# A change to a kernel

A Trainium2 kernel in raw Bass. Each change is traced through the code before it is run; then its result is given, and at the end why.

## The inputs

From the reference program:

~~~python
D_MODEL = 1024
BATCH = 1
SEQ = 128
DEPTH = 1
DEC_BATCH = 1
DEC_SEQ = 1024
PAST_LEN = 128
F32 = jnp.float32
GRID_W = 64
EPS = 1e-6
NEG = -1e30
M_HEADS = 4
M_WIDTH = D_MODEL // 2
M_DH = M_WIDTH // M_HEADS
M_CHUNK = 64
A_HEADS = 8
A_KV = 2
A_REP = A_HEADS // A_KV
A_DH = (D_MODEL // 2) // A_HEADS
WINDOW = 128
BLOCK = 128
ROPE_BASE = 10000.0
IN_SIZES = (M_WIDTH, M_WIDTH, M_WIDTH, M_WIDTH, 4 * M_HEADS, A_HEADS * A_DH, A_KV * A_DH, A_KV * A_DH)
IN_COLS = 4 * M_WIDTH + 4 * M_HEADS + (A_HEADS + 2 * A_KV) * A_DH
N_KEYS = 128
N_EXPERTS = N_KEYS * N_KEYS
P_HEADS = 8
P_DKEY = 256
P_HALF = P_DKEY // 2
P_TOPK = 16
P_TOKBLK = 128
kernel_name = 'hybrid_mlstm_swa_peer_diffusion_step'
_drawn_inputs = setup_inputs
def setup_inputs(seed: int = 0) -> dict:
    key = jax.random.key(seed)
    ks = jax.random.split(key, 28)
    def nrm(k, shape, s=1.0):
        return (s * jax.random.normal(k, shape)).astype(F32)
    gate_base = jnp.tile(jnp.repeat(jnp.array([0.0, 3.0], F32), M_HEADS), 2)
    return {
        'x_prompt': nrm(ks[0], (BATCH, SEQ, D_MODEL)),
        'x_sample': nrm(ks[1], (DEC_BATCH, DEC_SEQ, D_MODEL)),
        'c': nrm(ks[2], (DEC_BATCH, D_MODEL)),
        'cache_attn_k': nrm(ks[3], (DEC_BATCH, DEPTH, PAST_LEN, A_KV, A_DH)),
        'cache_attn_v': nrm(ks[4], (DEC_BATCH, DEPTH, PAST_LEN, A_KV, A_DH)),
        'state_mlstm_C': nrm(ks[5], (DEC_BATCH, DEPTH, 2, M_HEADS, M_DH, M_DH)),
        'state_mlstm_n': nrm(ks[6], (DEC_BATCH, DEPTH, 2, M_HEADS, M_DH)),
        'state_mlstm_m': nrm(ks[7], (DEC_BATCH, DEPTH, 2, M_HEADS)),
        'c_ctx': nrm(ks[8], (D_MODEL,)),
        'w_ada': nrm(ks[9], (DEPTH, D_MODEL, 6 * D_MODEL), D_MODEL ** -0.5),
        'b_ada': nrm(ks[10], (DEPTH, 6 * D_MODEL), 0.01),
        'norm1_g': 1.0 + nrm(ks[11], (DEPTH, D_MODEL), 0.05),
        'norm2_g': 1.0 + nrm(ks[12], (DEPTH, D_MODEL), 0.05),
        'w_in': nrm(ks[13], (DEPTH, D_MODEL, IN_COLS), D_MODEL ** -0.5),
        'b_gates': gate_base + nrm(ks[14], (DEPTH, 4 * M_HEADS), 0.5),
        'mh_norm_g': 1.0 + nrm(ks[15], (DEPTH, M_WIDTH), 0.05),
        'q_norm_g': 1.0 + nrm(ks[16], (DEPTH, A_DH), 0.05),
        'k_norm_g': 1.0 + nrm(ks[17], (DEPTH, A_DH), 0.05),
        'sink_logits': nrm(ks[18], (DEPTH, A_HEADS)),
        'w_out': nrm(ks[19], (DEPTH, D_MODEL, D_MODEL), D_MODEL ** -0.5),
        'peer_w_q': nrm(ks[20], (DEPTH, D_MODEL, P_HEADS * P_DKEY), D_MODEL ** -0.5),
        'peer_sub_a': nrm(ks[21], (DEPTH, N_KEYS, P_HALF), P_HALF ** -0.5),
        'peer_sub_b': nrm(ks[22], (DEPTH, N_KEYS, P_HALF), P_HALF ** -0.5),
        'peer_u': nrm(ks[23], (DEPTH, N_EXPERTS, D_MODEL), D_MODEL ** -0.5),
        'peer_v': nrm(ks[24], (DEPTH, N_EXPERTS, D_MODEL), P_HEADS ** -0.5),
    }
def setup_inputs(seed=0):
    import zlib
    import numpy as np
    out = dict(_drawn_inputs(seed))
    spreads = {}
    factors = {'state_mlstm_C': 5.638,
     'state_mlstm_n': 8.0,
     'state_mlstm_m': 8.0,
     'mh_norm_g': 3.198,
     'q_norm_g': 7.988,
     'sink_logits': 44.354}
    for name, (base, spread) in spreads.items():
        noise = np.random.default_rng([zlib.crc32(name.encode()), seed]).standard_normal(out[name].shape)
        drawn = base * np.exp(spread * noise) if base else spread * noise
        out[name] = __import__('jax').numpy.asarray(drawn.astype(out[name].dtype))
    for name, factor in factors.items():
        out[name] = (out[name] * factor).astype(out[name].dtype)
    return out
~~~

## The kernel

This version passes the check below. Parts that the changes do not touch are left out, as marked.

~~~python
from contextlib import ExitStack
from itertools import chain
import numpy as np
import concourse.bass as bass
from concourse import mybir
ALU = mybir.AluOpType
ACT = mybir.ActivationFunctionType
AX = mybir.AxisListType
F32 = mybir.dt.float32
U32 = mybir.dt.uint32
P = 128
D = 1024
KD = D // P
TILES = 9
COND = 2
MH, MW = 4, 512
AH, AKV, ADH = 8, 2, 64
QKH = AH + AKV
PH, TOPK = 8, 16
# ... lines 20 to 22 left out
ADA = 6 * D
# ... lines 24 to 26 left out
EPS = 1e-6
NEG = -1e30
C1 = P + 1
NC = 2
TOKS = P // NC
# ... lines 32 to 34 left out
class Count:
    def __init__(self, eng, sem, per=0, t=0, tick=None):
        self.eng, self.sem, self.base, self.k, self.tick = eng, sem, t * per, 0, tick
    def link(self, ins):
        self.k += 1
        ins.then_inc(self.sem, 1)
        self.eng.wait_ge(self.sem, self.base + self.k)
# ... lines 42 to 201 stand in the diff
    act.activation(g.soft[:], g.lf[:, bass.ds(t * P, P)], ACT.Abs).then_inc(g.s_soft, 1)
    act.wait_ge(g.s_soft, t * 3 + 1)
    act.activation(g.soft[:], g.soft[:], ACT.Exp, scale=-1.0).then_inc(g.s_soft, 1)
    act.wait_ge(g.s_soft, t * 3 + 2)
    act.activation(g.soft[:], g.soft[:], ACT.Ln, bias=1.0).then_inc(g.s_soft, 1)
def gate_rows(dve, g, t, c, both=None):
    cols = bass.ds(t * P, P)
# ... lines 209 to 226 left out
    if both is not None:
        both.link(dve.tensor_tensor_scan(g.mx[32:64, cols][:, ::-1], g.lf[32:64, cols][:, ::-1], g.li[32:64, cols][:, ::-1],
                                         g.mprev[32:64, 0:1], ALU.add, ALU.max))
        both.link(dve.tensor_tensor(g.cum[32:64, cols], g.cum[32:64, cols], g.mx[32:64, cols], ALU.subtract))
        dve.tensor_scalar(g.inter[32:64, cols], g.cum[32:64, cols], g.mprev[32:64, 0:1], None, ALU.add)
        dve.tensor_scalar(g.rows[1][64:64 + MH, cols], g.mx[32:32 + MH, cols], -1.0, None, ALU.mult)
        dve.tensor_scalar(g.rows[1][96:96 + MH, cols], g.rows[1][0:MH, cols], g.cum[32:32 + MH, 0:1], None, ALU.add)
        dve.tensor_scalar(g.rows[1][32:32 + MH, cols], g.cum[32:32 + MH, cols], g.mprev[32:32 + MH, 0:1], None, ALU.add)
# ... lines 235 to 240 stand in the diff
        def sem(name):
# ... lines 242 to 254 stand in the diff
        kv = sb("in_kv", [P, 3 * MW])
        q = sb("in_q", [P, MW])
        qkT = sb("in_qkT", [P, 2 * MW])
        aqT = sb("in_aqT", [P, 512])
        xTp = [psum("in_xT0"), psum("in_xT1")]
        zp = [psum(f"in_z{i}") for i in range(3)]
        qkTp = psum("in_qkTp")
# ... lines 262 to 268 stand in the diff
        s_hT0 = sem("in_hT_dve")
        s_hT1 = sem("in_hT_act")
        s_z = sem("in_z_done")
        s_zd = sem("in_z_out_dve")
        s_za = sem("in_z_out_act")
        s_mid = sem("in_dve_chain")
        s_rt_in = sem("in_meansq_done")
        s_rt = sem("in_sqrt_done")
# ... lines 277 to 281 left out
        s_attT = sem("in_attT_done")
        s_attTd = g.s_attTd
# ... lines 284 to 286 left out
        s_aqTe = sem("in_aqT_out")
# ... lines 288 to 294 stand in the diff
                sp.dma_start(g10[:], io.head_norm).then_inc(s_small, 16)
                sp.dma_start(bg[:], io.b_gates).then_inc(s_small, 16)
                def load_x(t):
# ... lines 298 to 310 stand in the diff
                    c = 1 if d == 0 else TILES - 1
                    sp.dma_start(g.mprev[32 * d:32 * d + MH, c:c + 1], io.m0[:, d:d + 1],
# ... lines 313 to 332 stand in the diff
                    src = heads[:, 0:QKH * ADH].rearrange("p (h s c) -> p h s c", s=2, c=ADH // 4)
                    dst = turned[:].rearrange("p (h s c) -> p h s c", s=2, c=ADH // 4)
# ... lines 335 to 346 stand in the diff
                def turn_x(t):
                    pe.wait_ge(s_xn, t + 1)
                    for k in range(KD):
                        mm = pe.transpose(xTp[k // 4][:, (k % 4) * P:(k % 4 + 1) * P], xn[:, k * P:(k + 1) * P], g.ident[:])
# ... lines 351 to 357 left out
                def tile(t, par, first=False, last=False):
                    pe.wait_ge(s_hT0, t + 1)
                    pe.wait_ge(s_hT1, t + 1)
                    for b, (c0, n) in enumerate(((C_A, 512), (C_R, REST), (C_Q, 512), (C_K, 512), (C_V, 512), (C_O, 512))):
                        if b >= 3 or not first:
                            if b < 2:
                                pe.wait_ge(s_za, t * 4 - 2 + b)
                            elif b == 2:
                                pe.wait_ge(s_za, t * 4)
                            elif b < 5:
                                pe.wait_ge(s_zd, t * 2 + (b - 2))
                            else:
                                pe.wait_ge(s_za, t * 4 + 1)
                        for k in range(KD):
# ... lines 372 to 378 stand in the diff
                                pe.wait_ge(s_qkTe, t * 2)
                            turn_head(t, 0)
                    pe.wait_ge(s_qkTe, t * 2 + 1)
                    turn_head(t, 1)
                    pe.wait_ge(s_att, t + 1)
                    if not first:
                        pe.wait_ge(s_aqTe, t)
                        pe.wait_ge(s_attTd, t)
                    for h in range(AH // 2):
# ... lines 388 to 400 stand in the diff
                    act.wait_ge(s_xT, t + 1)
                    for k in range(4, KD):
                        last = act.activation(hT[par][:, k, :], xTp[1][:, (k - 4) * P:(k - 3) * P], ACT.Identity,
                                              bias=g.shift[:, 0, k, cnd:cnd + 1], scale=g.scale[:, 0, k, cnd:cnd + 1])
                    last.then_inc(s_hT1, 1)
                def turned_head(t, i):
# ... lines 407 to 423 stand in the diff
                        act.wait_ge(s_aqT_out, t * 16)
                    act.wait_ge(s_z, t * 6 + 5)
                    act.activation(kv[:, MW:2 * MW], zp[1][:], ACT.Copy).then_inc(s_za, 1)
                    turned_head(t, 0)
                    act.wait_ge(s_z, t * 6 + 6)
                    act.activation(kv[:, 2 * MW:3 * MW], zp[2][:], ACT.Sigmoid).then_inc(s_za, 1)
                    turned_head(t, 1)
                    act.wait_ge(s_za, t * 4 + 4)
                    act.dma_start(g.kv_dram[t], kv[:]).then_inc(s_kv_out, 16)
                    act.wait_ge(s_qkTe, t * 2 + 2)
                    act.dma_start(g.qkT_dram[t], qkT[:]).then_inc(s_qkT_out, 16)
                    act.wait_ge(s_attT, t + 1)
# ... lines 436 to 448 stand in the diff
            @block.vector
            def _(dve):
                dve.wait_ge(s_small, 33)
# ... lines 452 to 457 left out
                for d in range(2):
                    last = dve.tensor_copy(g.sel[32 * d:32 * d + MH], g.ident[32 * d:32 * d + MH, 32 * d:32 * d + MH].unsqueeze(2)
# ... lines 460 to 462 left out
                def scaled(t, par, cnd):
                    dve.wait_ge(s_xT, t + 1)
                    for k in range(4):
                        last = dve.tensor_scalar(hT[par][:, k, :], xTp[0][:, k * P:(k + 1) * P], g.scale[:, 0, k, cnd:cnd + 1],
                                                 g.shift[:, 0, k, cnd:cnd + 1], ALU.mult, ALU.add)
                    last.then_inc(s_hT0, 1)
                def tile(t, par, first=False, seed=False, last=False):
# ... lines 470 to 475 left out
                    dve.tensor_copy(heads[:, 0:NQ].rearrange("p (r g d) -> p g r d", g=AKV, d=ADH),
                                    zp[0][:].rearrange("p (g r d) -> p g r d", g=AKV, d=ADH)).then_inc(s_zd, 1)
                    dve.wait_ge(s_z, t * 6 + 2)
                    dve.tensor_copy(heads[:, NQ:NQ + REST], zp[1][:, 0:REST]).then_inc(s_zd, 1)
# ... lines 480 to 493 stand in the diff
                        dve.wait_ge(g.s_new_kv, 1)
                    dve.wait_ge(s_swap, t + 1)
                    dve.wait_ge(s_trig, t * 16 + 16)
                    cos = trig[:, 0:ADH].unsqueeze(1).to_broadcast([P, QKH, ADH])
# ... lines 498 to 500 left out
                    c.link(dve.tensor_tensor(tv, tv, sin, ALU.mult))
                    dve.tensor_tensor(heads[:, 0:NK], heads[:, 0:NK], turned[:], ALU.add).then_inc(s_rope, 1)
                    dve.wait_ge(s_rope, t + 1)
                    dve.tensor_copy(g.av[:, t + 1, :], heads[:, NK:NK + AKV * ADH])
# ... lines 505 to 510 stand in the diff
                        gate_rows(dve, g, t - 1, Count(dve, s_gmid, GATE_LINKS, t - 1),
                                  Count(dve, s_pad, 7, 1) if seed else None)
                    dve.wait_ge(s_attT, t + 1)
# ... lines 514 to 526 stand in the diff
    PAIRS = SLOTS // NC
# ... lines 528 to 537 left out
    HALF = NSIDE // 2 * P
# ... lines 539 to 585 left out
    with ExitStack() as ctx:
        def sb(name, shape, dt=F32, **kw):
            return ctx.enter_context(nc.sbuf_tensor(name, shape, dt, **kw))
        def sem(name):
            return ctx.enter_context(nc.semaphore(name))
        def psum(name, shape=(P, 512)):
            return ctx.enter_context(nc.psum_tensor(name, list(shape), F32))
        def ml(name, shape, dt=F32):
            return g.state.enter_context(nc.sbuf_tensor(name, shape, dt))
# ... lines 595 to 598 left out
        cols = [ml(f"ml_cols{d}", [P, 5, MH]) for d in range(2)]
# ... lines 600 to 607 left out
        gate2 = sb("fx_gate2", [P, D])
# ... lines 609 to 621 left out
        ss = sb("rt_ss", [P, 1])
# ... lines 623 to 637 left out
        with ExitStack() as early:
            def esb(name, shape, dt=F32):
                return early.enter_context(nc.sbuf_tensor(name, shape, dt, side="right"))
# ... lines 641 to 664 left out
        acc = [psum(f"fx_acc{i}") for i in range(2)]
# ... lines 666 to 671 left out
        R = [x[:].rearrange("p (h n) -> p h n", n=256) for x in (acc[1], qP[0], qP[1])]
# ... lines 673 to 695 left out
        s_small = sem("fx_small_in")
        s_const = sem("fx_const_ready")
        s_wo = sem("at_w_out_in")
        s_wom = sem("at_w_out_scaled")
        s_g1 = sem("at_gate1_in")
        s_g2 = sem("fx_gate2_in")
# ... lines 702 to 705 left out
        s_x = sem("at_x_in")
# ... lines 707 to 725 left out
        s_xr = sem("rt_x1_in")
        s_sq = sem("rt_x1_squared")
        s_ms = sem("rt_x1_meansq")
        s_rt = sem("rt_x1_sqrt")
        s_rr = sem("rt_x1_rms_ready")
        s_xn = sem("rt_xn_ready")
# ... lines 732 to 760 left out
        with nc.Block() as block:
            @block.sync
            def _(sp):
# ... lines 764 to 780 left out
                def mixer(t):
                    for k in range(SUBS):
                        if k == (3 if t == 0 else 0):
                            load_h(t)
                        if k == 2 and t:
                            sp.wait_ge(s_x1o, t * 16)
                            sp.wait_ge(s_xn, 1)
                            sp.dma_start(x1[:], io.x[t]).then_inc(s_x, 16)
                        if k == 10 and t + 1 < TILES:
                            load_head(t + 1)
                        if k == 14:
# ... lines 792 to 798 stand in the diff
                        if m >= WQ:
# ... lines 800 to 819 left out
                    sp.dma_start(io.y[t], h2r[t % 2][0][:]).then_inc(s_st, 16)
# ... lines 821 to 827 stand in the diff
# ... lines 828 to 849 left out
                def pair(t, r):
                    if t and r == 2:
# ... lines 852 to 858 stand in the diff
                        sp.wait_ge(s_qd, NSIDE * STREAMED)
                        sp.wait_ge(s_x1o, TILES * 16)
                        for half in range(2):
                            part = slice(half * HALF, (half + 1) * HALF)
# ... lines 863 to 869 left out
                sp.dma_start(cv[:], io.cache_v).then_inc(s_small, 16)
                sp.dma_start(sink[:], io.sink).then_inc(s_small, 16)
                sp.dma_start(mhg[:], io.mh_g[0:1, :].rearrange("o (k p) -> p (o k)", p=P),
                             allow_slow_non_contiguous=True).then_inc(s_small, 16)
# ... lines 874 to 880 stand in the diff
# ... lines 881 to 886 left out
            def _(pool):
                c = Count(pool, s_pool)
                def mixer(t):
                    for k in range(SUBS):
# ... lines 891 to 894 left out
                        if k == 8:
                            pool.wait_ge(s_hr, t + 1)
                            pool.wait_ge(s_mo, t * 16 + 16)
                            hv = hs.rearrange("p (h n) -> p h n", h=MH)
# ... lines 899 to 1302 left out
            def _(dve):
# ... lines 1304 to 1412 left out
                def choose(t):
# ... lines 1414 to 1438 left out
                    HH = PH // 2
# ... lines 1440 to 1459 left out
                    HS = PH // NC
# ... lines 1461 to 1574 left out
def program(nc, tensors):
    ctx = ExitStack()
    io = Names()
    io.x = tensors["x"]
    io.cond_cols = tensors["cond_cols"]
    io.w_ada = tensors["w_ada"]
    io.b_ada = tensors["b_ada"]
    io.norm_cols = tensors["norm_cols"]
    io.w_in = tensors["w_in"]
    io.b_gates = tensors["b_gates"]
    io.head_norm = tensors["head_norm"]
    io.trig = tensors["trig"]
    io.m0 = tensors["m0"]
    io.c0 = tensors["c0"]
    io.cache_kT = tensors["cache_kT"]
    io.cache_v = tensors["cache_v"]
    io.att_mask = tensors["att_mask"]
    io.sink = tensors["sink"]
    io.mh_g = tensors["mh_g"]
    io.w_out = tensors["w_out"]
    io.w_q = tensors["w_q"]
    io.subT = tensors["subT"]
    io.uv = tensors["uv"]
    io.y = tensors["y"]
    io.new_kv = tensors["new_kv"]
    io.new_c = tensors["new_c"]
    io.new_m = tensors["new_m"]
    with ctx:
        def sb(name, shape, dt=F32):
            return ctx.enter_context(nc.sbuf_tensor(name, shape, dt))
        def dram(name, shape):
# ... lines 1606 to 1614 stand in the diff
        g.s_m0 = ctx.enter_context(nc.semaphore("m0_in"))
# ... lines 1616 to 1622 stand in the diff
        g.aqT_dram = dram("aqT_scratch", (TILES, P, 512))
        g.x1_dram = dram("x1_scratch", (TILES, P, D))
        with ExitStack() as mixers:
            def msb(name, shape, dt=F32):
                return mixers.enter_context(nc.sbuf_tensor(name, shape, dt))
            g.akT = msb("att_kT", [P, (TILES + 2) * P])
            g.av = msb("att_v", [P, TILES + 2, AKV * ADH])
            with ExitStack() as state:
                def ssb(name, shape, dt=F32):
                    return state.enter_context(nc.sbuf_tensor(name, shape, dt))
# ... lines 1633 to 1635 left out
                g.neg_after = ssb("neg_after", [P, MH, P])
# ... lines 1637 to 1640 left out
                g.back = ssb("gate_cum_back", [64, P])
# ... lines 1642 to 1647 stand in the diff
                    g.cum = ssb("gate_cum", [64, ROW])
# ... lines 1649 to 1653 left out
def layout(inputs):
# ... lines 1655 to 1657 left out
    def cols(a):
# ... lines 1659 to 1707 left out
OUTS = {
# ... lines 1709 to 1726 left out
    y, kv, cn, m = (r[f"result_{name}"] for name in OUTS)
    half = AKV * ADH
# ... lines 1729 to 1732 left out
~~~

## The check

Each version is built for the chip and then run in the instruction-level simulator with its race detector on. The run must end, and the outputs must be finite and agree with the reference within bounds. A version can fail by a data race, a semaphore race, a deadlock, NaN or inf, wrong values, a read of memory that it has not written, or a refusal by the build. The simulator fills memory that was never written with NaN and refuses most reads of bytes that still belong to an earlier tile. The race detector takes semaphore waits and drains, with what follows from them, as order. Queue order serves between TensorE's matmuls and transposes, except in the row-tile case below; on another engine it does not order a compute instruction's write after an earlier compute instruction's read, whatever the distance. It also counts as data races, when nothing orders them, two engines on one PSUM bank and 32-partition quadrant, reads included; two matmuls from different row tiles of one tiling mode into one bank and quadrant; and two Pool instructions in which different Q7 cores both read or both write the same 16 partitions, the cores being counted from each operand's start partition. A wait on an engine's compute instruction covers its earlier compute instructions. Most reads of SBUF or PSUM bytes last written under another tensor's name are refused, padding included.

## Change 1, to the kernel above

~~~diff
--- before.py
+++ after.py
@@ -42,160 +42,91 @@
         if self.tick is not None:
             self.eng.sem_inc(self.tick, 1)
 def conditioning(nc, g, io):
-    GROUPS = 3
-    GC = ADA // GROUPS
+    GC = 2 * D
     STRIPS = 4
     CH = GC // STRIPS
-    RING = 4
     with ExitStack() as ctx:
         def sb(name, shape, dt=F32):
             return ctx.enter_context(nc.sbuf_tensor(name, shape, dt))
         def sem(name):
             return ctx.enter_context(nc.semaphore(name))
-        wbuf = [sb(f"ada_w{j}", [P, GC]) for j in range(RING)]
-        mod = sb("ada_rows", [COND, ADA])
+        wbuf = [sb(f"ada_w{j}", [P, GC]) for j in range(KD)]
+        mod = sb("ada_rows", [COND, GC])
         cond = sb("ada_cond", [P, KD, COND])
-        silu = sb("ada_silu", [P, KD, COND])
-        norms = sb("ada_norms", [P, 2, KD])
-        sel2 = sb("ada_sel2", [COND, COND, P])
-        xt = sb("ada_x", [P, 2, D])
-        sq = sb("ada_sq", [P, D])
-        ss = sb("ada_ss", [P, TILES])
-        gate = [wbuf[i][:, 0:D] for i in range(2 * COND)]
-        acc = [ctx.enter_context(nc.psum_tensor(f"ada_acc{j}", [P, CH], F32)) for j in range(GROUPS)]
-        colT = ctx.enter_context(nc.psum_tensor("ada_colT", [P, 4, KD, COND], F32))
-        rowB = [ctx.enter_context(nc.psum_tensor(f"ada_rowB{j}", [P, CH], F32)) for j in range(4)]
+        acc = ctx.enter_context(nc.psum_tensor("ada_acc", [P, CH], F32))
+        colT = ctx.enter_context(nc.psum_tensor("ada_colT", [P, 2, KD, COND], F32))
         s_small = sem("ada_small_in")
-        s_x = [sem(f"ada_x_in{j}") for j in range(2)]
-        s_w = [sem(f"ada_w_in{j}") for j in range(RING)]
-        s_mm = sem("ada_chunk_done")
+        s_w = [sem(f"ada_w_in{j}") for j in range(KD // 2)]
         s_grp = sem("ada_group_done")
         s_mod = sem("ada_rows_ready")
         s_exp = sem("ada_exp_done")
         s_silu = sem("ada_silu_done")
-        s_sq = sem("ada_square_done")
-        s_ms = sem("ada_meansq_done")
-        s_rt = sem("ada_sqrt_done")
         s_dve = sem("ada_dve_chain")
         s_pool = sem("ada_pool_chain")
         s_const = sem("ada_const_done")
         s_col = sem("ada_cols_done")
-        s_row = sem("ada_row_done")
-        s_rowe = sem("ada_row_out")
-        s_gst = sem("ada_gates_stored")
         with nc.Block() as block:
             @block.sync
             def _(sp):
                 sp.dma_start(cond[:], io.cond_cols).then_inc(s_small, 16)
-                sp.dma_start(mod[:], io.b_ada).then_inc(s_small, 16)
-                sp.dma_start(norms[:], io.norm_cols).then_inc(s_small, 16)
-                for c in range(GROUPS * KD):
-                    grp, k = divmod(c, KD)
-                    if c >= RING:
-                        sp.wait_ge(s_mm, c - RING + 1)
-                    sp.dma_start(wbuf[c % RING][:], io.w_ada[k * P:(k + 1) * P, grp * GC:(grp + 1) * GC]
-                                 ).then_inc(s_w[c % RING], 16)
+                sp.dma_start(mod[:], io.b_ada[:, 0:GC]).then_inc(s_small, 16)
+                sp.dma_start(g.norms[:], io.norm_cols).then_inc(s_small, 16)
+                for k in range(KD):
+                    sp.dma_start(wbuf[k][:], io.w_ada[k * P:(k + 1) * P, 0:GC]).then_inc(s_w[k // 2], 16)
+                sp.dma_start(g.xn[:], io.x[0]).then_inc(g.s_x, 16)
                 for k in range(KD):
                     sp.dma_start(g.w_in[:, k, :], io.w_in[k * P:(k + 1) * P, :]).then_inc(g.s_w_in, 16)
-                for i in range(2 * COND):
-                    sp.wait_ge(s_rowe, 2 * i + 2)
-                    sp.dma_start(g.gate_dram[i], gate[i]).then_inc(s_gst, 16)
-                sp.wait_ge(s_gst, 32 * COND)
             @block.scalar
             def _(act):
-                for i in range(2):
-                    act.dma_start(xt[:, i, :], io.x[i]).then_inc(s_x[i], 16)
                 act.wait_ge(s_small, 48)
-                act.activation(silu[:], cond[:], ACT.Exp, scale=-1.0).then_inc(s_exp, 1)
-                for i in range(TILES):
-                    act.wait_ge(s_x[i % 2], 16 * (i // 2 + 1))
-                    act.activation(sq[:], xt[:, i % 2, :], ACT.Square, accum_out=ss[:, i:i + 1]).then_inc(s_sq, 1)
-                    act.wait_ge(s_sq, i + 1)
-                    if i + 2 < TILES:
-                        act.dma_start(xt[:, i % 2, :], io.x[i + 2]).then_inc(s_x[i % 2], 16)
-                act.wait_ge(s_ms, 1)
-                act.activation(g.rstd[:], g.rstd[:], ACT.Sqrt).then_inc(s_rt, 1)
+                act.activation(g.silu[:], cond[:], ACT.Exp, scale=-1.0).then_inc(s_exp, 1)
             @block.gpsimd
             def _(pool):
                 c = Count(pool, s_pool)
                 c.link(pool.memset(g.ident[:], 0.0))
-                c.link(pool.memset(sel2[:], 0.0))
                 c.link(pool.memset(g.neg_after[:], 0.0))
                 c.link(pool.memset(g.neg_before[:], 0.0))
-                c.link(pool.affine_select(out=g.ident[:], in_=g.ident[:], compare_op=ALU.not_equal, fill=1.0,
-                                          base=0, pattern=[[-1, P]], channel_multiplier=1))
-                c.link(pool.affine_select(out=sel2[:], in_=sel2[:], compare_op=ALU.not_equal, fill=1.0,
-                                          base=0, pattern=[[-1, COND], [0, P]], channel_multiplier=1))
-                c.link(pool.affine_select(out=g.neg_after[:], in_=g.neg_after[:], compare_op=ALU.is_ge, fill=NEG,
-                                          base=0, pattern=[[0, MH], [1, P]], channel_multiplier=-1))
+                pool.affine_select(out=g.ident[:], in_=g.ident[:], compare_op=ALU.not_equal, fill=1.0,
+                                   base=0, pattern=[[-1, P]], channel_multiplier=1).then_inc(s_const, 1)
+                pool.affine_select(out=g.neg_after[:], in_=g.neg_after[:], compare_op=ALU.is_ge, fill=NEG,
+                                   base=0, pattern=[[0, MH], [1, P]], channel_multiplier=-1)
                 pool.affine_select(out=g.neg_before[:], in_=g.neg_before[:], compare_op=ALU.is_ge, fill=NEG,
                                    base=0, pattern=[[0, MH], [-1, P]], channel_multiplier=1).then_inc(s_const, 1)
             @block.tensor
             def _(pe):
                 pe.wait_ge(s_silu, 1)
                 pe.wait_ge(s_small, 48)
-                for grp in range(GROUPS):
+                pe.wait_ge(s_const, 1)
+                for k in range(KD):
+                    pe.wait_ge(s_w[k // 2], 32)
+                    for s in range(STRIPS):
+                        pe.matmul(acc[32 * s:32 * s + COND, :], g.silu[:, k, :], wbuf[k][:, s * CH:(s + 1) * CH],
+                                  start=(k == 0), stop=False)
+                for s in range(STRIPS):
+                    mm = pe.matmul(acc[32 * s:32 * s + COND, :], g.ident[0:COND, 0:COND], mod[:, s * CH:(s + 1) * CH],
+                                   start=False, stop=True)
+                mm.then_inc(s_grp, 1)
+                pe.wait_ge(s_mod, STRIPS)
+                for i in range(2):
                     for k in range(KD):
-                        c = grp * KD + k
-                        pe.wait_ge(s_w[c % RING], 16 * (c // RING + 1))
-                        for s in range(STRIPS):
-                            mm = pe.matmul(acc[grp][32 * s:32 * s + COND, :], silu[:, k, :], wbuf[c % RING][:, s * CH:(s + 1) * CH],
-                                           start=(k == 0), stop=False)
-                        mm.then_inc(s_mm, 1)
-                    if grp == 0:
-                        pe.wait_ge(s_const, 1)
-                    for s in range(STRIPS):
-                        o = grp * GC + s * CH
-                        mm = pe.matmul(acc[grp][32 * s:32 * s + COND, :], g.ident[0:COND, 0:COND], mod[:, o:o + CH],
-                                       start=False, stop=True)
-                    mm.then_inc(s_grp, 1)
-                pe.wait_ge(s_mod, GROUPS * STRIPS)
-                for i, part in enumerate((0, 1, 3, 4)):
-                    for k in range(KD):
-                        mm = pe.transpose(colT[:, i, k, :], mod[:, part * D + k * P:part * D + (k + 1) * P],
-                                          g.ident[0:COND, 0:COND])
+                        mm = pe.transpose(colT[:, i, k, :], mod[:, i * D + k * P:i * D + (k + 1) * P], g.ident[0:COND, 0:COND])
                 mm.then_inc(s_col, 1)
-                n = 0
-                for part in (2, 5):
-                    for cnd in range(COND):
-                        for half in range(2):
-                            if n >= 4:
-                                pe.wait_ge(s_rowe, n - 3)
-                            o = part * D + half * 512
-                            pe.matmul(rowB[n % 4][:], sel2[:, cnd, :], mod[:, o:o + 512],
-                                      start=True, stop=True).then_inc(s_row, 1)
-                            n += 1
             @block.vector
             def _(dve):
                 c = Count(dve, s_dve)
                 dve.wait_ge(s_exp, 1)
                 dve.wait_ge(s_small, 48)
-                c.link(dve.tensor_scalar(silu[:], silu[:], 1.0, None, ALU.add))
-                c.link(dve.reciprocal(silu[:], silu[:]))
-                dve.tensor_tensor(silu[:], silu[:], cond[:], ALU.mult).then_inc(s_silu, 1)
-                dve.wait_ge(s_sq, TILES)
-                dve.tensor_scalar(g.rstd[:], ss[:], 1.0 / D, EPS, ALU.mult, ALU.add).then_inc(s_ms, 1)
-                dve.wait_ge(s_rt, 1)
-                c.link(dve.reciprocal(g.rstd[:], g.rstd[:]))
-                for grp in range(GROUPS):
-                    dve.wait_ge(s_grp, grp + 1)
-                    for s in range(STRIPS):
-                        o = grp * GC + s * CH
-                        dve.tensor_copy(mod[:, o:o + CH], acc[grp][32 * s:32 * s + COND, :]).then_inc(s_mod, 1)
+                c.link(dve.tensor_scalar(g.silu[:], g.silu[:], 1.0, None, ALU.add))
+                c.link(dve.reciprocal(g.silu[:], g.silu[:]))
+                dve.tensor_tensor(g.silu[:], g.silu[:], cond[:], ALU.mult).then_inc(s_silu, 1)
+                dve.wait_ge(s_grp, 1)
+                for s in range(STRIPS):
+                    dve.tensor_copy(mod[:, s * CH:(s + 1) * CH], acc[32 * s:32 * s + COND, :]).then_inc(s_mod, 1)
                 dve.wait_ge(s_col, 1)
-                for i in range(2):
-                    c.link(dve.tensor_copy(g.shift[:, i], colT[:, 2 * i]))
-                    c.link(dve.tensor_scalar(g.scale[:, i], colT[:, 2 * i + 1], 1.0, None, ALU.add))
-                    c.link(dve.tensor_tensor(g.scale[:, i], g.scale[:, i],
-                                             norms[:, i].unsqueeze(2).to_broadcast([P, KD, COND]), ALU.mult))
-                n = 0
-                for i in range(2):
-                    for cnd in range(COND):
-                        for half in range(2):
-                            dve.wait_ge(s_row, n + 1)
-                            dve.tensor_copy(gate[i * COND + cnd][:, half * 512:(half + 1) * 512],
-                                            rowB[n % 4][:]).then_inc(s_rowe, 1)
-                            n += 1
+                dve.tensor_copy(g.shift[:, 0], colT[:, 0])
+                c.link(dve.tensor_scalar(g.scale[:, 0], colT[:, 1], 1.0, None, ALU.add))
+                c.link(dve.tensor_tensor(g.scale[:, 0], g.scale[:, 0],
+                                         g.norms[:, 0].unsqueeze(2).to_broadcast([P, KD, COND]), ALU.mult))
 GATE_LINKS = 4
 def gate_logs(act, g, t, s_in):
     act.wait_ge(s_in, t + 1)
@@ -235,6 +166,9 @@
     dve.tensor_scalar(g.rows[0][32:32 + MH, cols], g.cum[0:MH, cols], g.mprev[0:MH, bass.ds(t, 1)], None,
                       ALU.add).then_inc(g.s_rows, 1)
 def project_in(nc, g, io):
+    AW = 3
+    PARTS = (2, 3, 4, 5)
+    EACH = KD // 2
     with ExitStack() as ctx:
         def sb(name, shape, dt=F32):
             return ctx.enter_context(nc.sbuf_tensor(name, shape, dt))
@@ -242,13 +176,18 @@
             return ctx.enter_context(nc.semaphore(name))
         def psum(name):
             return ctx.enter_context(nc.psum_tensor(name, [P, 512], F32))
-        xn = sb("in_xn", [P, D])
+        xn = g.xn
+        junk = sb("in_square", [P, D])
+        ada_w = [sb(f"in_ada_w{i}", [P, D]) for i in range(AW)]
+        ada_acc = [sb(f"in_ada_acc{i}", [P, D]) for i in range(COND)]
+        ada_b = sb("in_ada_bias", [P, D])
+        one = sb("in_one", [P, 1])
         hT = [sb(f"in_hT{i}", [P, KD, P]) for i in range(2)]
         trig = sb("in_trig", [P, 2 * ADH])
         heads = sb("in_heads", [P, QKH * ADH + AKV * ADH + 4 * MH])
         sqh = sb("in_sqh", [P, QKH * ADH])
         turned = sb("in_turned", [P, QKH * ADH])
-        rms = sb("in_rms", [P, QKH])
+        rms = sb("in_rms", [P, QKH + 1])
         g10 = sb("in_g10", [P, QKH * ADH])
         bg = sb("in_bg", [P, 4 * MH])
         gates = sb("in_gates", [P, P])
@@ -262,7 +201,16 @@
         aqTp = psum("in_aqTp")
         akTp = psum("in_akTp")
         s_small = sem("in_small_in")
-        s_x = sem("in_x_in")
+        s_x = g.s_x
+        s_xsq = sem("in_x_squared")
+        s_xr = sem("in_x_rms_ready")
+        s_aw = [sem(f"in_ada_w_in{i}") for i in range(AW)]
+        s_ab = sem("in_ada_bias_in")
+        s_a = sem("in_ada_summed")
+        s_at = sem("in_ada_turned")
+        s_ae = sem("in_ada_out")
+        s_ac = sem("in_ada_chain")
+        s_gst = sem("in_gate_row_stored")
         s_xn = sem("in_xn_ready")
         s_trig = sem("in_trig_in")
         s_xT = sem("in_xT_done")
@@ -288,7 +236,7 @@
         s_aqT_out = sem("in_aqT_stored")
         s_pad = sem("in_pads_zeroed")
         s_gmid = sem("in_gate_chain")
-        MID = 6
+        MID = 5
         with nc.Block() as block:
             @block.sync
             def _(sp):
@@ -298,13 +246,33 @@
                     sp.dma_start(xn[:], io.x[t]).then_inc(s_x, 16)
                 def load_trig(t):
                     sp.dma_start(trig[:], io.trig[t]).then_inc(s_trig, 16)
+                def ada(t):
+                    if t % 2 == 0 and t:
+                        n = t // 2 - 1
+                        if PARTS[n] in (2, 5):
+                            sp.wait_ge(s_ae, n + 1)
+                            for cnd in range(COND):
+                                sp.dma_start(g.gate_dram[n // 3 * COND + cnd:n // 3 * COND + cnd + 1, :],
+                                             junk[32 * cnd:32 * cnd + 1, :]).then_inc(s_gst, 16)
+                    if t < 2 * len(PARTS):
+                        o = PARTS[t // 2] * D
+                        if t % 2 == 0:
+                            if t:
+                                sp.wait_ge(s_a, COND * (t * EACH))
+                            else:
+                                sp.wait_ge(s_ac, 1)
+                            sp.dma_start(ada_b[0:1, :], io.b_ada[0:1, o:o + D]).then_inc(s_ab, 16)
+                        for m in range(t * EACH, (t + 1) * EACH):
+                            if m >= AW:
+                                sp.wait_ge(s_a, COND * (m - AW + 1))
+                            k = m % KD
+                            sp.dma_start(ada_w[m % AW][:], io.w_ada[k * P:(k + 1) * P, o:o + D]).then_inc(s_aw[m % AW], 16)
                 def tile(t, last=False):
                     if not last:
                         sp.wait_ge(s_xT, t + 1)
                         load_x(t + 1)
                     sp.wait_ge(s_rope, t)
                     load_trig(t)
-                load_x(0)
                 load_trig(0)
                 sp.wait_ge(s_pad, 7)
                 for d in range(2):
@@ -313,20 +281,22 @@
                                  allow_slow_non_contiguous=True).then_inc(g.s_m0, 16)
                 sp.wait_ge(s_xT, 1)
                 load_x(1)
+                ada(0)
                 sp.wait_ge(g.s_m0, 32)
                 sp.wait_ge(g.s_new_kv, 1)
                 sp.dma_start(io.new_kv, g.new_kv[:]).then_inc(g.s_m0, 16)
-                with sp.Fori(1, TILES - 1) as t:
-                    tile(t)
-                tile(TILES - 1, True)
+                for t in range(1, TILES):
+                    tile(t, t == TILES - 1)
+                    ada(t)
                 sp.wait_ge(g.s_m0, 48)
+                sp.wait_ge(s_gst, 16 * 2 * COND)
             @block.gpsimd
             def _(pool):
                 pool.memset(gates[:], 0.0).then_inc(s_small, 1)
                 def normalise(t):
                     pool.wait_ge(s_x, t * 16 + 16)
-                    pool.tensor_tensor(xn[:], xn[:], g.rstd[:, bass.ds(t, 1)].to_broadcast([P, D]),
-                                       ALU.mult).then_inc(s_xn, 1)
+                    pool.wait_ge(s_xr, t + 1)
+                    pool.tensor_tensor(xn[:], xn[:], rms[:, QKH:QKH + 1].to_broadcast([P, D]), ALU.mult).then_inc(s_xn, 1)
                 def swap(t):
                     pool.wait_ge(s_normed, t + 1)
                     pool.sem_inc(g.s_tick, 1)
@@ -335,12 +305,10 @@
                     pool.tensor_copy(dst[:, :, 0, :], src[:, :, 1, :])
                     pool.tensor_copy(dst[:, :, 1, :], src[:, :, 0, :]).then_inc(s_swap, 1)
                 normalise(0)
-                normalise(1)
-                swap(0)
-                with pool.Fori(1, TILES - 1) as t:
-                    normalise(t + 1)
+                for t in range(TILES):
                     swap(t)
-                swap(TILES - 1)
+                    if t + 1 < TILES:
+                        normalise(t + 1)
             @block.tensor
             def _(pe):
                 pe.wait_ge(g.s_w_in, 16 * KD)
@@ -372,7 +340,12 @@
                             mm = pe.matmul(zp[b % 3][:, 0:n], hT[par][:, k, :], g.w_in[:, k, c0:c0 + n],
                                            start=(k == 0), stop=(k == KD - 1))
                         mm.then_inc(s_z, 1)
-                        if b == 2 and not last:
+                        if b == 1 and t and t % 2 == 0:
+                            pe.wait_ge(s_attTd, t)
+                            ada_out(t // 2 - 1)
+                        if b == 3 and t >= 2:
+                            pe.wait_ge(s_ae, t // 2)
+                        if b == 3 and not last:
                             turn_x(t + 1)
                         if b == 4:
                             if not first:
@@ -388,13 +361,21 @@
                         pe.transpose(aqTp[:, h * P:(h + 1) * P], heads[:, h * P:(h + 1) * P], g.ident[:])
                     pe.transpose(akTp[:, 0:P], heads[:, AH * ADH:QKH * ADH], g.ident[:])
                     pe.transpose(akTp[:, 2 * P:3 * P], gates[:], g.ident[:]).then_inc(s_attT, 1)
+                def ada_out(n):
+                    pe.wait_ge(s_a, COND * (n + 1) * KD)
+                    for cnd in range(COND):
+                        if PARTS[n] in (3, 4):
+                            for k in range(KD):
+                                mm = pe.matmul(akTp[:, 3 * P + k * COND + cnd:3 * P + k * COND + cnd + 1],
+                                               ada_acc[cnd][:, k * P:(k + 1) * P], one[:], start=True, stop=True)
+                        else:
+                            for half in range(2):
+                                mm = pe.matmul(xTp[half][32 * cnd:32 * cnd + 1, :], one[:],
+                                               ada_acc[cnd][:, half * 512:(half + 1) * 512], start=True, stop=True)
+                    mm.then_inc(s_at, 1)
                 turn_x(0)
-                tile(0, 0, first=True)
-                tile(1, 1)
-                with pe.Fori(0, (TILES - 3) // 2) as i:
-                    tile(i * 2 + 2, 0)
-                    tile(i * 2 + 3, 1)
-                tile(TILES - 1, 0, last=True)
+                for t in range(TILES):
+                    tile(t, t % 2, first=t == 0, last=t == TILES - 1)
             @block.scalar
             def _(act):
                 def scaled(t, par, cnd):
@@ -407,17 +388,19 @@
                     act.wait_ge(s_qkT, t * 2 + (i + 1))
                     act.activation(qkT[:, i * MW:(i + 1) * MW], qkTp[:], ACT.Copy).then_inc(s_qkTe, 1)
                 def tile(t, par, first=False, last=False):
-                    act.wait_ge(s_rt_in, t + 1)
+                    if not last:
+                        squared(t + 1)
+                    act.wait_ge(s_rt_in, t + 2)
                     act.activation(rms[:], rms[:], ACT.Sqrt).then_inc(s_rt, 1)
                     act.wait_ge(s_z, t * 6 + 3)
                     if not first:
                         act.wait_ge(s_qkT, t * 2)
                         act.wait_ge(s_kv_out, t * 16)
                     act.activation(q[:], zp[2][:], ACT.Copy, scale=float(P) ** -0.5).then_inc(s_za, 1)
+                    act.wait_ge(s_z, t * 6 + 4)
+                    act.activation(kv[:, 0:MW], zp[0][:], ACT.Copy).then_inc(s_za, 1)
                     if not last:
                         scaled(t + 1, 1 - par, 1)
-                    act.wait_ge(s_z, t * 6 + 4)
-                    act.activation(kv[:, 0:MW], zp[0][:], ACT.Copy).then_inc(s_za, 1)
                     if not first:
                         gate_logs(act, g, t - 1, s_attTd)
                         act.wait_ge(s_qkT_out, t * 16)
@@ -436,13 +419,18 @@
                     act.activation(aqT[:], aqTp[:], ACT.Copy).then_inc(s_aqTe, 1)
                     act.wait_ge(s_aqTe, t + 1)
                     act.dma_start(g.aqT_dram[t], aqT[:]).then_inc(s_aqT_out, 16)
+                def squared(t):
+                    act.wait_ge(s_x, t * 16 + 16)
+                    if t == 4:
+                        act.wait_ge(s_gst, 16 * COND)
+                    act.activation(junk[:], xn[:], ACT.Square, scale=(ADH / D) ** 0.5,
+                                   accum_out=rms[:, QKH:QKH + 1]).then_inc(s_xsq, 1)
+                squared(0)
+                act.wait_ge(s_rt_in, 1)
+                act.activation(rms[:, QKH:QKH + 1], rms[:, QKH:QKH + 1], ACT.Sqrt).then_inc(s_rt, 1)
                 scaled(0, 0, 0)
-                tile(0, 0, first=True)
-                tile(1, 1)
-                with act.Fori(0, (TILES - 3) // 2) as i:
-                    tile(i * 2 + 2, 0)
-                    tile(i * 2 + 3, 1)
-                tile(TILES - 1, 0, last=True)
+                for t in range(TILES):
+                    tile(t, t % 2, first=t == 0, last=t == TILES - 1)
                 act.wait_ge(s_kv_out, 16 * TILES)
                 act.wait_ge(s_qkT_out, 16 * TILES)
                 act.wait_ge(s_aqT_out, 16 * TILES)
@@ -480,14 +468,20 @@
                     dve.wait_ge(s_zd, t * 2 + 2)
                     c.link(dve.tensor_tensor(sqh[:], heads[:, 0:NK], heads[:, 0:NK], ALU.mult))
                     hv = heads[:, 0:NK].rearrange("p (h d) -> p h d", d=ADH)
-                    c.link(dve.tensor_reduce(rms[:], sqh[:].rearrange("p (h d) -> p h d", d=ADH), AX.X, ALU.add))
+                    c.link(dve.tensor_reduce(rms[:, 0:QKH], sqh[:].rearrange("p (h d) -> p h d", d=ADH), AX.X, ALU.add))
+                    if not last:
+                        dve.wait_ge(s_xsq, t + 2)
                     dve.tensor_scalar(rms[:], rms[:], 1.0 / ADH, EPS, ALU.mult, ALU.add).then_inc(s_rt_in, 1)
-                    dve.wait_ge(s_rt, t + 1)
-                    c.link(dve.reciprocal(rms[:], rms[:]))
-                    c.link(dve.tensor_tensor(hv, hv, rms[:].unsqueeze(2).to_broadcast([P, QKH, ADH]), ALU.mult))
+                    dve.wait_ge(s_rt, t + 2)
+                    dve.reciprocal(rms[:], rms[:]).then_inc(s_xr, 1)
+                    dve.wait_ge(s_xr, t + 2)
+                    c.link(dve.tensor_tensor(hv, hv, rms[:, 0:QKH].unsqueeze(2).to_broadcast([P, QKH, ADH]), ALU.mult))
                     dve.tensor_tensor(heads[:, 0:NK], heads[:, 0:NK], g10[:], ALU.mult).then_inc(s_normed, 1)
-                    if not last:
-                        scaled(t + 1, 1 - par, 1)
+                    adds = range(t * EACH, (t + 1) * EACH) if t < 2 * len(PARTS) else ()
+                    if t and t % 2 == 0:
+                        ada_take(t // 2 - 1)
+                    for m in adds[:1]:
+                        ada_add(m)
                     dve.wait_ge(s_normed, t + 1)
                     if first:
                         dve.tensor_copy(g.new_kv[:], heads[:, NQ:NQ + 2 * AKV * ADH]).then_inc(g.s_new_kv, 1)
@@ -505,6 +499,12 @@
                     gv = gates[:].rearrange("p (s d r) -> p s d r", s=2, d=2)[:, :, :, 0:MH]
                     dve.tensor_tensor(gv, heads[:, NK + AKV * ADH:].rearrange("p (d s r) -> p s d r", d=2, s=2),
                                       bg[:].rearrange("p (d s r) -> p s d r", d=2, s=2), ALU.add).then_inc(s_att, 1)
+                    for m in adds[1:2]:
+                        ada_add(m)
+                    if not last:
+                        scaled(t + 1, 1 - par, 1)
+                    for m in adds[2:]:
+                        ada_add(m)
                     if not first:
                         if seed:
                             dve.wait_ge(g.s_m0, 32)
@@ -514,13 +514,43 @@
                     dve.tensor_copy(g.akT[:, bass.ds(t * P + P, P)], akTp[:, 0:P])
                     dve.tensor_copy(g.li[:, bass.ds(t * P, P)], akTp[0:64, 2 * P:3 * P])
                     dve.tensor_copy(g.lf[:, bass.ds(t * P, P)], akTp[64:P, 2 * P:3 * P]).then_inc(s_attTd, 1)
+                def ada_add(m):
+                    k = m % KD
+                    if k == 0:
+                        dve.wait_ge(s_ab, 16 * (m // KD + 1))
+                        if m:
+                            dve.wait_ge(s_at, m // KD)
+                    else:
+                        dve.wait_ge(s_a, COND * m)
+                    dve.wait_ge(s_aw[m % AW], 16 * (m // AW + 1))
+                    for cnd in range(COND):
+                        dve.scalar_tensor_tensor(ada_acc[cnd][:], ada_w[m % AW][:], g.silu[:, k, cnd:cnd + 1],
+                                                 ada_b[:] if k == 0 else ada_acc[cnd][:], ALU.mult, ALU.add).then_inc(s_a, 1)
+                def ada_take(n):
+                    dve.wait_ge(s_at, n + 1)
+                    cols = akTp[:, 3 * P:3 * P + KD * COND].rearrange("p (k c) -> p k c", c=COND)
+                    if PARTS[n] == 3:
+                        dve.tensor_copy(g.shift[:, 1], cols).then_inc(s_ae, 1)
+                    elif PARTS[n] == 4:
+                        ca.link(dve.tensor_scalar(g.scale[:, 1], cols, 1.0, None, ALU.add))
+                        dve.tensor_tensor(g.scale[:, 1], g.scale[:, 1],
+                                          g.norms[:, 1].unsqueeze(2).to_broadcast([P, KD, COND]), ALU.mult).then_inc(s_ae, 1)
+                    else:
+                        for half in range(2):
+                            for cnd in range(COND):
+                                ins = dve.tensor_copy(junk[32 * cnd:32 * cnd + 1, half * 512:(half + 1) * 512],
+                                                      xTp[half][32 * cnd:32 * cnd + 1, :])
+                        ins.then_inc(s_ae, 1)
+                ca = Count(dve, s_ac)
+                dve.memset(one[:], 1.0)
+                ca.link(dve.memset(ada_b[:], 0.0))
+                dve.wait_ge(s_xsq, 1)
+                dve.tensor_scalar(rms[:, QKH:QKH + 1], rms[:, QKH:QKH + 1], 1.0 / ADH, EPS, ALU.mult, ALU.add).then_inc(s_rt_in, 1)
+                dve.wait_ge(s_rt, 1)
+                dve.reciprocal(rms[:, QKH:QKH + 1], rms[:, QKH:QKH + 1]).then_inc(s_xr, 1)
                 scaled(0, 0, 0)
-                tile(0, 0, first=True)
-                tile(1, 1, seed=True)
-                with dve.Fori(0, (TILES - 3) // 2) as i:
-                    tile(i * 2 + 2, 0)
-                    tile(i * 2 + 3, 1)
-                tile(TILES - 1, 0, last=True)
+                for t in range(TILES):
+                    tile(t, t % 2, first=t == 0, seed=t == 1, last=t == TILES - 1)
 def mix_and_experts(nc, g, io):
     GROUP = 8
     DEPTH = GROUP // NC
@@ -792,7 +822,7 @@
                             sp.wait_ge(s_x1, t * 2 + 2)
                             sp.dma_start(g.x1_dram[t], x1[:]).then_inc(s_x1o, 16)
                             if t == 0:
-                                sp.dma_start(gate1[:], g.gate_dram[1]).then_inc(s_g1, 16)
+                                sp.dma_start(gate1[:], g.gate_dram[1:1 + 1, :].to_broadcast([P, D])).then_inc(s_g1, 16)
                         yield
                 def chunk(m):
                     if m < NSIDE * STREAMED:
@@ -821,7 +851,7 @@
                 def begin():
                     for d in range(2):
                         sp.wait_ge(s_hst[d], 16 * TILES)
-                    sp.dma_start(gate2[:], g.gate_dram[COND]).then_inc(s_g2, 16)
+                    sp.dma_start(gate2[:], g.gate_dram[COND:COND + 1, :].to_broadcast([P, D])).then_inc(s_g2, 16)
                 def load_cell(u):
                     t, d = divmod(u, 2)
                     ti = tiles(t)[d]
@@ -852,7 +882,7 @@
                         load_x1(t - 1)
                     if t == 1 and r == 4:
                         sp.wait_ge(s_gated, 2)
-                        sp.dma_start(gate2[:], g.gate_dram[COND + 1]).then_inc(s_g2, 16)
+                        sp.dma_start(gate2[:], g.gate_dram[COND + 1:COND + 1 + 1, :].to_broadcast([P, D])).then_inc(s_g2, 16)
                     if t and r == 12:
                         store_y(t - 1)
                     if t == STREAMED - 1 and r == start(t):
@@ -874,7 +904,7 @@
                 sp.dma_start(subT[:], io.subT).then_inc(s_small, 16)
                 load_head(0)
                 sp.dma_start(x1[:], io.x[0]).then_inc(s_x, 16)
-                sp.dma_start(gate1[:], g.gate_dram[0]).then_inc(s_g1, 16)
+                sp.dma_start(gate1[:], g.gate_dram[0:0 + 1, :].to_broadcast([P, D])).then_inc(s_g1, 16)
                 for k in range(KD):
                     sp.dma_start(w_out[:, k, :], io.w_out[k * P:(k + 1) * P, :]).then_inc(s_wo, 16)
                 for m in range(WQ):
@@ -1606,9 +1636,11 @@
             return nc.dram_tensor(name, shape, F32, kind="Internal").ap()
         g = Names()
         g.ident = sb("ident", [P, P])
-        g.rstd = sb("rstd", [P, TILES])
+        g.norms = sb("norms", [P, 2, KD])
+        g.silu = sb("silu", [P, KD, COND])
         g.shift = sb("shift", [P, 2, KD, COND])
         g.scale = sb("scale", [P, 2, KD, COND])
+        g.s_x = ctx.enter_context(nc.semaphore("in_x_in"))
         g.s_w_in = ctx.enter_context(nc.semaphore("w_in_in"))
         g.s_tick = ctx.enter_context(nc.semaphore("tick"))
         g.s_new_kv = ctx.enter_context(nc.semaphore("new_kv_ready"))
@@ -1616,7 +1648,7 @@
         g.s_soft = ctx.enter_context(nc.semaphore("gate_softplus_ready"))
         g.s_rows = ctx.enter_context(nc.semaphore("gate_rows_ready"))
         g.s_attTd = ctx.enter_context(nc.semaphore("in_attT_out_dve"))
-        g.gate_dram = dram("gate_scratch", (2 * COND, P, D))
+        g.gate_dram = dram("gate_scratch", (2 * COND, D))
         g.kv_dram = dram("kv_scratch", (TILES, P, 3 * MW))
         g.h_dram = dram("h_scratch", (2, TILES, P, MW))
         g.qkT_dram = dram("qkT_scratch", (TILES, P, 2 * MW))
@@ -1642,6 +1674,7 @@
                 g.li = ssb("gate_in", [64, ROW])
                 with ExitStack() as weights:
                     g.w_in = weights.enter_context(nc.sbuf_tensor("w_in", [P, KD, IN_COLS], F32, side="right"))
+                    g.xn = weights.enter_context(nc.sbuf_tensor("in_xn", [P, D], F32, side="right"))
                     conditioning(nc, g, io)
                     g.new_kv = weights.enter_context(nc.sbuf_tensor("new_kv", [P, 2 * AKV * ADH], F32, side="right"))
                     g.lf = ssb("gate_forget", [64, ROW])
~~~

### Trace

1. Hunks in order.
- `conditioning`: `GC = 2*D`, eight `wbuf`, one `acc` bank, `colT` with two parts, x row sums and gate rows gone, `g.silu`/`g.norms` persistent, `io.x[0]` loaded into `g.xn` with `g.s_x`.
- `project_in` buffers: `junk`, three `ada_w`, two `ada_acc`, `ada_b`, `one`, `rms` widened to 11 columns; new semaphores; `MID` 6 to 5.
- SP: `ada(t)`, loops unrolled. Pool: `s_xr` wait, swap before next normalise.
- PE: `ada_out`, `turn_x` moved to b==3. ACT: `squared`, kv copy before `scaled`. DVE: `ada_add`, `ada_take`, later `scaled`.
- mix: gate loads broadcast one row. `program`: `gate_dram` is (4, D), `g.xn` on the right side.

2. `conditioning`. CH is 2048/4 = 512, one bank. PE waits `s_w[k // 2]` for 32: exactly the two DMAs on that semaphore, so the full count means both landed. `mod` is read by the bias matmuls before `s_grp`, and DVE overwrites it after. The transposes wait `s_mod` 4. Part 0 becomes shift and part 1 scale, as in the old mapping. PE needs only `g.ident`, whose `affine_select` raises `s_const` to 1. The two neg masks have no waiter in this block; a later `s_swap` wait on Pool covers earlier Pool work before the mixers use them.

3. `g.xn`: its DMA crosses the block end. `squared(0)` waits `s_x` 16 and `normalise(0)` waits 16, under the same tensor, so it is not a read under another name. `load_x(0)` is gone, and `load_x(1)` brings 32, matching `t*16+16`.

4. Scale of the mean square. `scale=(ADH / D) ** 0.5` is 0.25, so the accumulator holds sum/16; times 1/64 gives sum/1024. Values agree.

5. Is column 10 of `rms` raced? `squared(t+1)` writes it in ACT tile t. The reader of the old value is `normalise(t)`. x[t+1] loads only after `s_xT >= t+1`, which follows `s_xn` t+1, which follows that read. DVE then waits `s_xsq` t+2; counts are 1 from `squared(0)` and t+2 from `squared(t+1)`. `s_rt_in`, `s_rt` and `s_xr` each get one initial count, so t+2 is right in tiles 0, 4 and 8. In tile 8 no square occurs; the full-width ops process a stale but positive finite value. Pool's `normalise(8)` read precedes it, since DVE waits `s_z` of tile 8, which needs the transposed x[8]. Closed.

6. xn: ACT reads it in `squared(t)`, and Pool overwrites in place after `s_xr` t+1, which descends from `s_xsq` t+1. Ordered.

7. `MID`: the link around the reciprocal is removed and replaced by `s_xr`, so 6 becomes 5. The Count's creation is in left-out lines.

8. `ada` ring. Tile 0: m=0,1,2 load freely and m=3 waits `s_a >= 2`, given by `ada_add(0)`, for which trig(0) and x[1] are already loaded. Tile 2: `ada_b` waits `s_a >= 16` (adds 0..7); m=8..10 need 12, 14, 16; m=11 needs 18, that is `ada_add(8)`. DVE reaches add 8 after `ada_take(0)`. Last: m=31 in tile 7 needs 58, adds 0..28, and add 28 is the first of tile 7. Each `s_aw` semaphore has one DMA in flight, since buffer reuse waits on the add that waited for the previous one.

9. Does SP deadlock in `ada(2)`? It waits `s_ae >= 1` after x[3] and trig(2) are issued. `ada_take(0)` waits `s_at` 1, from PE after b==1, which waits `s_attTd >= 2` (DVE tile 1) and `s_a >= 16` (tile 1). No link returns to SP's later work. PE's wait on `s_ae` at b==3 needs DVE only up to `ada_take`, before its `scaled`. `turn_x(t+1)` needs `normalise(t+1)`, after `swap(t)`, after `s_normed`: DVE issues that before anything depending on b==3. No cycle.

10. PSUM in `ada_out`. For n=0 and 3 it writes `xTp[half]` rows 0 and 32. Both readers of turned x[t] finished: `s_hT0`, `s_hT1` at t+1 were waited at tile start. DVE reads out before `s_ae`, which PE waits before `turn_x(t+1)` (t=8 has no turn). For n=1, 2 it writes akTp columns 384..399, after `s_attTd >= t`, which covers all DVE copies from akTp; the closing transposes follow the `s_ae` wait. All these matmuls use K=128, so no differing row tiles.

11. Arithmetic of `ada_out`: `ada_acc` holds per-partition partial sums, bias only in partition 0 because the rest of `ada_b` is zeroed and SP waits `s_ac` 1 first. The `one` product sums partitions: [128,1] as columns, [1,512] as rows. Columns k*COND+cnd match the rearrangement in `ada_take`.

12. `ada_acc` reuse: `ada_add(8)` waits `s_at` 1, attached to the last matmul; the Trainium skill's TensorE page says matmuls complete in program order. Adds with `k` other than 0 wait `s_a >= COND*m`.

13. `junk`: `squared(3)` writes it in tile 2; DVE waited `s_xsq` 4 before `ada_take(0)`. Stores wait `s_ae` 1; `squared(4)` waits `s_gst` 32, exactly both stores. The next two stores come at n=3, long after. ACT's own rewrites are separated by `s_rt_in`. Rows: n//3*2+cnd gives 0, 1, then 2, 3; SP ends on 64. The mix loads read rows 1, 2, 3 and 0 accordingly.

14. Operands: scalar_tensor_tensor has SBUF inputs all from partition 0. Pool touches no PSUM. PSUM writes are fp32. ACT's moved kv copy keeps the `s_za` order q, kv0, so PE's counts hold.

15. Space. `g.cum` is allocated after `g.lf`, so conditioning has room: w_in 90624, wbuf 65536, mod 8192, xn 4096 are 168448 before smaller items. In `project_in`, locals are about 34480 + 28672 = 63152; w_in, xn, new_kv 95744; persistent and cache tensors about 12160; masks 4096. That is about 175150. Seven [.., 1152] rows would add 32256, giving 207406, plus sel and small ones near 3 KB, against about 208 KiB. `ROW` and several state tensors are in left-out lines, so the total cannot be closed; the printed lines show no overflow.

16. Weighing: no race, cycle or wrong value found. The riskiest new access is DVE's write to `junk` beside ACT's squares, closed by `act.wait_ge(s_gst, 16 * COND)` and `dve.wait_ge(s_xsq, t + 2)`. The remaining doubt is SBUF space. A pass is expected.

Verdict before the run: it passes the check (chance of passing: 77 in 100).

### Result

The version passed the check.

## Why change 1 passed

A near version failed with a data race:

~~~text
PsumBankConflict: PSUM bank conflict (core 0): DVE READ(in_akTp) and the earlier PE WRITE(in_akTp) both use PSUM bank 7, partitions 0-31, and nothing orders them: the earlier instruction is PE instruction #354 and engine DVE is only synchronized with PE instructions through #344.
Prior Instruction I-753 :  PE Matmult out=[dt.float32@in_akTp_set+387:[[512, 128], [1, 1]]] in=[dt.float32@in_one_set:[[1, 128], [1, 1]], dt.float32@in_ada_acc1_set+128:[[1024, 128], [1, 128]]] start_tensor_calc=True stop_tensor_calc=True tile_size=(128, 128) tile_position=(0, 0) 
[cut]
~~~

From that version to this one:

~~~diff
--- before.py
+++ after.py
@@ -341,7 +341,10 @@
                                            start=(k == 0), stop=(k == KD - 1))
                         mm.then_inc(s_z, 1)
+                        if b == 1 and t and t % 2 == 0:
+                            pe.wait_ge(s_attTd, t)
+                            ada_out(t // 2 - 1)
+                        if b == 3 and t >= 2:
+                            pe.wait_ge(s_ae, t // 2)
                         if b == 3 and not last:
-                            if t >= 2:
-                                pe.wait_ge(s_ae, t // 2)
                             turn_x(t + 1)
                         if b == 4:
@@ -373,8 +376,4 @@
                 turn_x(0)
                 for t in range(TILES):
-                    if t and t % 2 == 0:
-                        pe.wait_ge(s_hT0, t + 1)
-                        pe.wait_ge(s_hT1, t + 1)
-                        ada_out(t // 2 - 1)
                     tile(t, t % 2, first=t == 0, last=t == TILES - 1)
             @block.scalar
~~~

The easiest place to break is `akTp`, one bank. DVE copies `akT`, `li` and `lf` out of it at the end of each tile, and `ada_out` for parts 3 and 4 writes its columns 384 to 399. Disjoint columns do not help: by the Trainium skill's PSUM page and the check's rule, two engines on one bank and quadrant conflict.

The line that orders them is `pe.wait_ge(s_attTd, t)`. Its t-th increment is on the last DVE copy of tile t-1.

The near version called `ada_out` before `tile(t, ...)`, after waiting for `s_hT0` and `s_hT1` at t+1; inside, `ada_out` also waits for `s_a`, but the last add it needs is issued in DVE's previous tile before that tile's `akTp` copies. The `s_hT0` count comes from `scaled(t + 1, ...)` in DVE's previous tile, which is issued before that tile's `akTp` copies. PE could therefore write while DVE read.

The message fits: output offset 387 is 3*128 + 1*2 + 1, so k=1, cnd=1, matching `in_ada_acc1_set+128`. Likely this is n=1 at t=4, and #344 is the transpose carrying `s_attT`: ten matmuls later is #354. The message names neither the tile nor the exact copy.

The way back is closed too: DVE reads after `s_at`, and PE waits `s_ae` at b==3 before its closing transposes. That wait now also stands in the last tile.

On a chip. No chip run of this version is shown, and a pass in the simulator leaves that open.

The trace in hindsight. The forecast was right. Step 10 decided it, with `s_attTd >= t` "covers all DVE copies from akTp" and the `s_ae` wait before the closing transposes; step 9 showed these waits make no cycle. Step 16 named the `junk` write as the riskiest access, while the near version's run shows a race on `akTp`; both are ordered here.

Step 7 rested on the left-out creation of the Count that uses `MID`, and step 15 guessed seven [.., 1152] rows because `ROW` and several state tensors are not printed. The pass settles both: the counts hold and the build found space. Step 2's cover for the neg masks also leaned on unprinted readers; the check reported no race there.

To carry over. When new matmuls borrow spare columns of a PSUM bank that another engine still reads, check that semaphore waits or drains, with what follows from them, order TensorE after that engine's last read of the bank, for example by a wait on the semaphore of that read or of a later compute instruction of that engine, and do not rely on one raised earlier in the same tile by the same engine.
